# A change to a kernel

A Trainium2 kernel in Tile for eight cores. Each change is traced through the code before it is run; then its result is given, and at the end why.

## The inputs

From the reference program:

~~~python
D_MODEL = 1024
BATCH = 1
SEQ = 512
DEPTH = 2
N_META = 16
GRID_W = 64
N_HEADS = 8
N_KV_HEADS = 2
HEAD_DIM = 128
GQA_GROUP = N_HEADS // N_KV_HEADS
ATTN_WIDTH = N_HEADS * HEAD_DIM
KV_WIDTH = N_KV_HEADS * HEAD_DIM
ROT_HALF = HEAD_DIM // 2
ROPE_THETA = 10000.0
Q_BLOCK = 128
F_GROUPS = 4
F_GROUP_DIM = 128
F_WIDTH = F_GROUPS * F_GROUP_DIM
N_BRANCH = 2
IN_WIDTH = 2 * F_WIDTH + 2 * ATTN_WIDTH + 2 * KV_WIDTH + N_BRANCH * D_MODEL
EPS = 1e-6
kernel_name = "hybrid_fnet_axialgqa_gated_encoder"
_drawn_inputs = setup_float32
def setup_float32(seed: int = 0) -> dict:
    key = jax.random.key(0)
    ks = jax.random.split(key, 12)
    f32 = jnp.float32
    x = jax.random.normal(ks[0], (BATCH, SEQ, D_MODEL), f32)
    meta_tokens = jax.random.normal(ks[1], (N_META, D_MODEL), f32)
    norm_g = 1.0 + 0.02 * jax.random.normal(ks[2], (DEPTH, D_MODEL), f32)
    w_in = jax.random.normal(ks[3], (DEPTH, D_MODEL, IN_WIDTH), f32) * D_MODEL ** -0.5
    b_gate = 0.02 * jax.random.normal(ks[4], (DEPTH, N_BRANCH * D_MODEL), f32)
    q_norm_g = 1.0 + 0.02 * jax.random.normal(ks[5], (DEPTH, HEAD_DIM), f32)
    k_norm_g = 1.0 + 0.02 * jax.random.normal(ks[6], (DEPTH, HEAD_DIM), f32)
    w_fmix = jax.random.normal(ks[7], (DEPTH, F_GROUPS, F_GROUP_DIM, F_GROUP_DIM), f32) * F_GROUP_DIM ** -0.5
    w_fproj = jax.random.normal(ks[8], (DEPTH, F_WIDTH, D_MODEL), f32) * F_WIDTH ** -0.5
    w_aproj = jax.random.normal(ks[9], (DEPTH, ATTN_WIDTH, D_MODEL), f32) * ATTN_WIDTH ** -0.5
    w_out = jax.random.normal(ks[10], (DEPTH, D_MODEL, D_MODEL), f32) * D_MODEL ** -0.5
    return {"x": x, "meta_tokens": meta_tokens, "norm_g": norm_g, "w_in": w_in, "b_gate": b_gate,
            "q_norm_g": q_norm_g, "k_norm_g": k_norm_g, "w_fmix": w_fmix, "w_fproj": w_fproj,
            "w_aproj": w_aproj, "w_out": w_out}
def setup_float32(seed=0):
    import zlib
    import numpy as np
    out = dict(_drawn_inputs(seed))
    spreads = {}
    factors = {'norm_g': 5.81, 'b_gate': 8.0, 'q_norm_g': 8.0, 'k_norm_g': 8.0}
    for name, (base, spread) in spreads.items():
        noise = np.random.default_rng([zlib.crc32(name.encode()), seed]).standard_normal(out[name].shape)
        drawn = base * np.exp(spread * noise) if base else spread * noise
        out[name] = __import__('jax').numpy.asarray(drawn.astype(out[name].dtype))
    for name, factor in factors.items():
        out[name] = (out[name] * factor).astype(out[name].dtype)
    return out
def setup_inputs():
    return {k: jnp.asarray(v).astype(jnp.bfloat16) for k, v in setup_float32(0).items()}
~~~

## The kernel

This version passes the check below.

~~~python
import numpy as np
from concourse import mybir
import concourse.bass as bass
AF = mybir.ActivationFunctionType
ALU = mybir.AluOpType
AX = mybir.AxisListType
fp16 = mybir.dt.float16
bf16 = mybir.dt.bfloat16
f32 = mybir.dt.float32
NC = 8
T = 66
S = 528
SH = 265
KD = 8
EPS = 1e-6
GROUPS = [list(range(8))]
def input_shard_spec():
    eight = ("core_a", "core_b", "hbm")
    return {"x": (None, eight, None), "meta_tokens": (eight, None)}
def _positions():
    ref = np.zeros((NC, T), np.int64)
    for r in range(NC):
        ref[r, :64] = 16 + 64 * r + np.arange(64)
        ref[r, 64:] = 2 * r + np.arange(2)
    return ref
def _constants():
    ref = _positions()
    flat = ref.reshape(-1)
    tok = flat - 16
    row = np.where(tok >= 0, tok // 64, 0).astype(np.float64)
    col = np.where(tok >= 0, tok % 64, 0).astype(np.float64)
    inv = 10000.0 ** (-np.arange(0, 64, 2) / 64.0)
    ang = np.zeros((128, S))
    for d in range(128):
        ang[d] = (row if d < 64 else col) * inv[d % 32]
    full = np.stack([np.cos(ang), np.sin(ang)], axis=1).astype(np.float32)
    own = np.ascontiguousarray(full.reshape(128, 2, NC, T).transpose(0, 2, 1, 3))
    rot = np.zeros((128, 128), np.float16)
    for d in range(128):
        if d % 64 < 32:
            rot[d + 32, d] = -1.0
        else:
            rot[d - 32, d] = 1.0
    order = np.concatenate([ref[:, :64].reshape(-1), ref[:, 64:].reshape(-1)])
    where = {int(v): i for i, v in enumerate(flat)}
    rows = np.array([where[int(v)] for v in order])
    ph = 2 * np.pi * ((flat[:, None] * np.arange(SH)[None, :]) % S) / S
    cm = (np.cos(ph) / np.sqrt(S))[rows].astype(np.float16)
    sm = (np.sin(ph) / np.sqrt(S))[rows].astype(np.float16)
    dd = np.arange(128)
    phd = 2 * np.pi * ((dd[:, None] * dd[None, :]) % 128) / 128
    sc = 0.5 / np.sqrt(128)
    csd = np.zeros((128, 2, 128), np.float16)
    for h in range(2):
        csd[:, h, :64] = np.cos(phd)[:, 64 * h:64 * h + 64] * sc
        csd[:, h, 64:] = -np.sin(phd)[:, 64 * h:64 * h + 64] * sc
    eye = np.eye(128, dtype=np.float16)
    eye_bf = (np.eye(128, dtype=np.uint16) * 0x3F80).view(np.float16)
    pack = np.concatenate([eye_bf, eye, rot, csd.reshape(128, 256)], axis=1)
    return pack, full.astype(np.float16), own, cm, sm
def kernel(tc, ins, outs):
    nc = tc.nc
    x, meta = ins["x"], ins["meta_tokens"]
    w_in, out = ins["w_in"], outs[0]
    pack_n, full_n, own_n, cm_n, sm_n = _constants()
    pack_d, full_d, own_d = nc.inline_tensor(pack_n, name="pack_c"), nc.inline_tensor(full_n, name="rope_c"), nc.inline_tensor(own_n, name="ropeown_c")
    cm_d, sm_d = nc.inline_tensor(cm_n, name="cm_c"), nc.inline_tensor(sm_n, name="sm_c")
    i32 = mybir.dt.int32
    from contextlib import ExitStack
    with ExitStack() as es:
        wp = es.enter_context(tc.sbuf_pool(name="weights", bufs=1))
        sb = es.enter_context(tc.sbuf_pool(name="work", bufs=1))
        pt_pool = es.enter_context(tc.sbuf_pool(name="prob", bufs=2))
        ps2 = es.enter_context(tc.psum_pool(name="ps2", bufs=2))
        ps1 = es.enter_context(tc.psum_pool(name="ps1", bufs=4))
        def big():
            return ps2.tile([128, 2, 512], f32, name="big")
        def small(shape, dt=f32):
            return ps1.tile(shape, dt, name="small")
        def after(inst, earlier):
            tc.add_manual_dep(inst.ins, earlier.ins.name, mybir.DependencyInfo(mybir.DependencyClass.Sync, mybir.DependencyReason.DATA), reason="order of transfers")
        def queued(inst, earlier):
            tc.add_manual_dep(inst.ins, earlier.ins.name, mybir.DependencyInfo(mybir.DependencyClass.NoSync, mybir.DependencyReason.DATA), reason="issue order")
        issued = []
        gate = []
        def dma(out, in_, kb, window=1024):
            d = nc.sync.dma_start(out=out, in_=in_)
            if gate:
                after(d, gate.pop())
                del issued[:-1]
                issued[0] = (issued[0][0], 0)
            room = window - kb
            for e, sz in reversed(issued):
                room -= sz
                if room < 0:
                    after(d, e)
                    break
            if issued:
                queued(d, issued[-1][0])
            issued.append((d, kb))
            return d
        pack = wp.tile([128, 640], fp16, name="pack")
        xo = sb.tile([T, 1024], bf16, name="xo")
        dma(xo[0:64, :], x[0], 0)
        nc.gpsimd.dma_start(out=xo[64:66, :], in_=meta[:, :])
        nc.scalar.dma_start(out=pack[:], in_=pack_d[:, :])
        vec = sb.tile([16, 128], bf16, name="vec")
        vec2 = sb.tile([8, 128], bf16, name="vec2")
        nc.scalar.dma_start(out=vec[0:16, :], in_=ins["norm_g"][:, :].rearrange("l (k p) -> (l k) p", p=128))
        one = sb.tile([128, 1], f32, name="one")
        nc.vector.memset(one[:], 0.0)
        tc.keep_in_program_order(nc.scalar.activation(one[:], one[:], AF.Sqrt))
        ropeo = wp.tile([128, 2, T], f32, name="ropeo")
        nc.gpsimd.dma_start(out=ropeo[:], in_=own_d[:, bass.ds(nc.gpsimd.partition_id(), 1)].rearrange("p o i t -> p (o i) t"))
        nc.scalar.dma_start(out=vec2[0:2, :], in_=ins["q_norm_g"][:, :])
        nc.scalar.dma_start(out=vec2[2:4, :], in_=ins["k_norm_g"][:, :])
        idb = pack[:, 0:128].bitcast(bf16)
        id16, rot = pack[:, 128:256], pack[:, 256:384]
        csd = pack[:, 384:640].rearrange("p (h c) -> p h c", h=2)
        W = [dict(), dict()]
        def load_cols(l, nm, start, n, step=256, tag=None, window=1024):
            t = wp.tile([128, KD, n], bf16, name=f"{nm}{l}", tag=tag or f"{nm}{l}")
            v = w_in[l][:, bass.ds(start, n)].rearrange("(k p) c -> p k c", p=128)
            st = min(KD, max(1, step * 4 // n))
            for a in range(0, KD, st):
                dma(t[:, a:a + st], v[:, a:a + st], st * n // 4, window)
            W[l][nm] = t
        def load_rows(l, nm, src, kt, tag=None):
            t = wp.tile([128, kt, 1024], bf16, name=f"{nm}{l}", tag=tag or f"{nm}{l}")
            v = src[l].rearrange("(k p) c -> p k c", p=128)
            for a in range(kt):
                dma(t[:, a:a + 1], v[:, a:a + 1], 256)
            W[l][nm] = t
        load_cols(0, "k", 2048, 256, window=9999)
        w_q0 = wp.tile([128, KD, 1024], bf16, name="q0", tag="aprojB")
        q0_v = w_in[0][:, 1024:2048].rearrange("(k p) c -> p k c", p=128)
        q0_loads = [dma(w_q0[:, :, 256 * a:256 * a + 256], q0_v[:, :, 256 * a:256 * a + 256], 512, 9999) for a in range(4)]
        pid = nc.sync.partition_id()
        load_cols(0, "fv", pid * 64, 64, window=9999)
        load_cols(0, "v", 2304, 256, window=9999)
        for ll in range(2):
            dma(vec2[4 + 2 * ll:6 + 2 * ll, :], ins["b_gate"][ll, bass.ds(pid * 256, 256)].rearrange("(b c) -> b c", c=128), 1)
        cm = wp.tile([128, 4, SH], fp16, name="cm")
        sm = wp.tile([128, 4, SH], fp16, name="sm")
        cm5 = wp.tile([128, SH], fp16, name="cm5")
        sm5 = wp.tile([128, SH], fp16, name="sm5")
        nc.gpsimd.memset(cm5[:], 0.0)
        nc.gpsimd.memset(sm5[:], 0.0)
        rope = wp.tile([128, 2, S], fp16, name="rope")
        def load_layer_a(l):
            if l == 1:
                load_cols(l, "k", 2048, 256)
                load_cols(l, "v", 2304, 256)
                load_cols(l, "q", pid * 128 + 1024, 128)
                dma(rope[:], full_d[:, :, :], 264)
            if l == 0:
                for t, t5, d in ((cm, cm5, cm_d), (sm, sm5, sm_d)):
                    dma(t[:], d[0:512, :].rearrange("(j p) s -> p j s", p=128), 265)
                    dma(t5[0:16, :], d[512:528, :], 8)
        def load_layer_a2(l):
            if l == 1:
                load_cols(l, "ag", pid * 128 + 2560, 128)
                load_cols(l, "fv", pid * 64, 64)
            load_cols(l, "gt", pid * 256 + 3584, 256)
            if l == 0:
                load_cols(l, "fg", 512, 512)
            t = wp.tile([128, 4, 128], bf16, name=f"fmix{l}")
            dma(t[:], ins["w_fmix"][l].rearrange("g c d -> c g d"), 128)
            W[l]["fmix"] = t
        def load_layer_b(l):
            if l == 1:
                load_cols(l, "fg", 512, 512)
            load_rows(l, "fproj", ins["w_fproj"], 4, tag="fproj")
            load_rows(l, "aproj", ins["w_aproj"], 8, tag="aproj" + "AB"[l])
            load_rows(l, "wout", ins["w_out"], 8, tag="wout")
        onesd = wp.tile([128, 128], bf16, name="onesd")
        nc.vector.memset(onesd[:], 1.0 / 128)
        onesf = wp.tile([128, 128], f32, name="onesf")
        nc.vector.memset(onesf[:], 1.0 / 128)
        onesn = wp.tile([128, 128], bf16, name="onesn")
        nc.vector.memset(onesn[:], 1.0 / 1024)
        mir = wp.tile([128, 1], f32, name="mir")
        nc.vector.memset(mir[0:64], 1.0)
        nc.vector.memset(mir[64:128], -1.0)
        epst = wp.tile([128, 1], f32, name="epst")
        nc.vector.memset(epst[:], EPS)
        def rsqrt(src, shape, nm, pool, bias=None, out=None):
            y = pool.tile(shape, f32, name=nm + "y")
            bias = epst[0:shape[0]] if bias is None else bias
            keep_sq["a"] = nc.scalar.activation(y[:], src, AF.Sqrt, bias=bias)
            z = y if out is None else out
            nc.vector.reciprocal(z[:], y[:])
            return z
        keep_sq = {}
        def table(func, behind):
            a = nc.scalar.activation(one[:], one[:], func)
            queued(a, behind)
            return a
        def exchange(dst, src, stream=None, behind=None, **kw):
            return exchange_n([(dst, src, kw)], stream, behind)
        def exchange_n(parts, stream=None, behind=None, later=()):
            dsts = [p[0] for p in parts] + [p[0] for p in later]
            with tc.collective(replica_groups=GROUPS, shared_outs=dsts, sems=2 if later else 1, stream=stream) as cc:
                sets = [(list(parts), cc.sems[0])] + ([(list(later), cc.sems[1])] if later else [])
                incs = []
                for some, sem in sets:
                    inc = 0
                    for i, (dst, src, kw) in enumerate(some):
                        inc += cc.remote_dma_broadcast_einops(dst, src, remote_sem=sem, **kw)
                        if i == 0 and behind is not None:
                            after(cc.last_trigger, behind)
                    incs.append(inc)
                for (some, sem), inc in zip(sets, incs):
                    cc.wait_inc(sem, inc, acquire=[p[0] for p in some])
                return cc.last_trigger
        ones1 = wp.tile([T, 128], f32, name="ones1")
        nc.vector.memset(ones1[:], 1.0)
        wrm = sb.tile([128, 512], bf16, name="wrm", tag="gsend")
        nc.vector.memset(wrm[:], 0.0)
        def keep_clock(n, cols=512):
            p = big()
            for _ in range(n):
                nc.tensor.matmul(p[:, 0, 0:cols], wrm[:, 0:128], wrm[:, 0:cols], start=True, stop=True)
        keep_clock(7)
        start = big()
        hp = start[:, 0].bitcast(bf16)[:, 0:KD * T].rearrange("p (k t) -> p k t", k=KD)
        vp = start[:, 0].bitcast(bf16)[:, 576:592]
        nc.tensor.transpose(vp, vec[:], idb[0:16, 0:16])
        vt = wp.tile([128, 16], f32, name="vt")
        nc.vector.tensor_copy(vt[:], vp)
        for k in range(KD):
            nc.tensor.transpose(hp[:, k, :], xo[:, k * 128:(k + 1) * 128], idb[0:T, 0:T])
        keep_clock(6, 256)
        rotf = wp.tile([128, 128], f32, name="rotf")
        nc.gpsimd.tensor_copy(rotf[:], rot)
        idf = wp.tile([128, 128], f32, name="idf")
        nc.gpsimd.tensor_copy(idf[:], id16)
        vp2 = start[:, 0].bitcast(bf16)[:, 600:604]
        nc.tensor.transpose(vp2, vec2[0:4, :], idb[0:4, 0:4])
        vt2 = wp.tile([128, 4], f32, name="vt2")
        nc.vector.tensor_copy(vt2[:], vp2)
        qg = wp.tile([128, 2], f32, name="qg")
        nc.vector.tensor_scalar(qg[:], vt2[:, 0:2], 128.0 ** -0.5, None, ALU.mult)
        kg = vt2[:, 2:4]
        kcs = wp.tile([128, 2, 2, T], f32, name="kcs")
        for ll in range(2):
            nc.gpsimd.tensor_scalar(kcs[:, ll], ropeo[:], kg[:, ll:ll + 1], None, ALU.mult)
        qcs = wp.tile([128, 2, T], f32, name="qcs")
        nc.gpsimd.tensor_scalar(qcs[:], ropeo[:], qg[:, 0:1], None, ALU.mult)
        bgt = wp.tile([128, 4], f32, name="bgt")
        h = sb.tile([128, KD, T], f32, name="h0", tag="hA")
        hsrc = hp
        for l in range(2):
            precise = l == 0
            w = W[l]
            ng = vt[:, 8 * l:8 * l + 8]
            hs = sb.tile([128, KD, T], bf16, name="hs")
            hg = sb.tile([128, KD, T], f32, name="hg")
            xh = sb.tile([128, KD, T], fp16, name="xh")
            halves = (slice(0, 4), slice(4, 8))
            for sl in halves:
                nc.vector.tensor_tensor(hg[:, sl], hsrc[:, sl], ng[:, sl].unsqueeze(2).to_broadcast([128, 4, T]), ALU.mult)
            if precise:
                xgh = sb.tile([128, KD, T], bf16, name="xgh")
                xgl = sb.tile([128, KD, T], bf16, name="xgl")
                for sl in halves:
                    nc.scalar.copy(xgh[:, sl], hg[:, sl])
                for sl in halves:
                    nc.vector.tensor_tensor(xgl[:, sl], hg[:, sl], xgh[:, sl], ALU.subtract)
            for sl in halves:
                nc.scalar.activation(hs[:, sl], hsrc[:, sl], AF.Square)
            msp = start[:, 1, 0:T] if precise else small([128, T])[:]
            for k in range(KD):
                nc.tensor.matmul(msp, onesn[:], hs[:, k, :], start=k == 0, stop=k == KD - 1)
            def normalize():
                if precise:
                    nc.gpsimd.tensor_tensor(xh[:], hg[:], rsall[:, 0:T].unsqueeze(1).to_broadcast([128, KD, T]), ALU.mult)
                else:
                    rs = rsqrt(msp, [128, T], "rs", sb)
                    for sl in halves:
                        nc.vector.tensor_tensor(xh[:, sl], hg[:, sl], rs[:].unsqueeze(1).to_broadcast([128, 4, T]), ALU.mult)
            if precise:
                msx = start[0:T, 0, 400:401]
                for k in range(KD):
                    nc.tensor.matmul(msx, hs[:, k, :], onesn[:, 0:1], start=k == 0, stop=k == KD - 1)
                tx = sb.tile([T, 3], f32, name="tx")
                e2t = sb.tile([T, 1], f32, name="e2t")
                nc.vector.tensor_scalar(e2t[:], msx, EPS, EPS * EPS, ALU.mult, ALU.add)
                nc.scalar.activation(tx[:, 0:1], msx, AF.Sqrt, bias=epst[0:T])
                e2d = sb.tile([128, 64], bf16, name="e2d")
                nc.vector.tensor_scalar(e2d[:], msp[:, 0:64], EPS, EPS * EPS, ALU.mult, ALU.add)
                e2 = sb.tile([128, NC, 2], bf16, name="e2")
                nc.vector.tensor_scalar(e2[:], msp[:, 64:66].unsqueeze(1).to_broadcast([128, NC, 2]), EPS, EPS * EPS, ALU.mult, ALU.add)
            else:
                normalize()
            parts_own = [xgh, xgl] if precise else [xh]
            xa2 = [sb.tile([128, NC, 4, T], fp16, name=f"xa{i}") for i in range(2)]
            if not precise:
                rows = [(xa2[i][:], xh[:, 4 * i:4 * i + 4], dict(repeat="R p k t -> S p R k t")) for i in range(2)]
                gate.append(exchange_n(rows[:1], later=rows[1:]))
                load_layer_a2(1)
                load_layer_b(1)
            def xat(k, r0, r1, t0=0, t1=T):
                return xa2[k // 4][:, r0:r1, k % 4, t0:t1]
            if l == 1:
                keep_clock(10)
            kbig = big() if precise else None
            kps = kbig[:, 1, 0:132].rearrange("p (h t) -> p h t", h=2) if precise else small([128, 2, T])[:]
            for hd in range(2):
                n = 0
                for src in parts_own:
                    for k in range(KD):
                        nc.tensor.matmul(kps[:, hd, :], w["k"][:, k, hd * 128:hd * 128 + 128], src[:, k, :],
                                         start=n == 0, stop=n == KD * len(parts_own) - 1)
                        n += 1
            def v_proj():
                vps = kbig[0:T, 1, 256:512] if precise else small([T, 256])[:]
                for k in range(KD):
                    nc.tensor.matmul(vps, xh[:, k, :], w["v"][:, k, :], start=k == 0, stop=k == KD - 1)
                for hd in range(2):
                    vsrc = vps[:, hd * 128:hd * 128 + 128].unsqueeze(1).to_broadcast([T, 4, 128])
                    vc = nc.scalar.copy(vsend[:, 4 * hd:4 * hd + 4, :], vsrc)
                    if precise:
                        queued(vc, hi_done)
            sdt = f32 if precise else bf16
            ones_s = onesf if precise else onesd
            ksq = sb.tile([128, 2, T], sdt, name=f"ksq{l}", tag="ksq")
            nc.scalar.activation(ksq[:], kps, AF.Square)
            pdt = f32 if precise else fp16
            ka = sb.tile([128, 2, 2, T], pdt, name=f"ka{l}", tag="ka")
            for i in range(2):
                nc.vector.tensor_tensor(ka[:, i], kps, kcs[:, l, i:i + 1, :].to_broadcast([128, 2, T]), ALU.mult)
            kaux = kbig[:, 0] if precise else small([128, 264])[:]
            kr = kaux[:, 0:132].rearrange("p (h t) -> p h t", h=2)
            if precise:
                for hd in range(2):
                    nc.tensor.matmul(kaux[0:T, 140 + hd:141 + hd], ksq[:, hd, :], onesf[:, 0:1], start=True, stop=True)
                nc.tensor.matmul(kr, idf[:], ka[:, 0], start=True, stop=False)
                kms_mm = nc.tensor.matmul(kr, rotf[:], ka[:, 1], start=False, stop=True)
                nc.scalar.activation(tx[:, 1:3], kaux[0:T, 140:142], AF.Sqrt, bias=e2t[:])
                ty = sb.tile([T, 3], f32, name="ty")
                nc.vector.reciprocal(ty[:], tx[:])
                dg = sb.tile([T, 3, T], f32, name="dg")
                nc.vector.tensor_tensor(dg[:], idf[0:T, 0:T].unsqueeze(1).to_broadcast([T, 3, T]), ty[:].unsqueeze(2).to_broadcast([T, 3, T]), ALU.mult)
                col_mm = nc.tensor.matmul(kaux[:, 144:342], ones1[:], dg[:].rearrange("p a t -> p (a t)"), start=True, stop=True)
                rsall = sb.tile([128, 3 * T], f32, name="rsall")
                nc.scalar.copy(rsall[:], kaux[:, 144:342])
                krs = rsall[:, T:].rearrange("p (h t) -> p h t", h=2)
                normalize()
            else:
                kms = kaux[:, 132:264].rearrange("p (h t) -> p h t", h=2)
                nc.tensor.matmul(kms, ones_s[:], ksq[:], start=True, stop=True)
                nc.tensor.matmul(kr, id16, ka[:, 0], start=True, stop=False)
                nc.tensor.matmul(kr, rot, ka[:, 1], start=False, stop=True)
                krs = rsqrt(kms, [128, 2, T], "krs", sb)[:]
            nk = 2 if precise else 1
            kf = sb.tile([128, 2, T], f32, name="kf")
            ksend = sb.tile([128, NC, nk, T], fp16, name=f"ksend{l}", tag="ksend")
            nc.vector.tensor_tensor(kf[:], kr, krs, ALU.mult)
            for hd in range(2):
                bsrc = kf[:, hd, :].unsqueeze(1).to_broadcast([128, 4, T])
                nc.scalar.copy(ksend[:, 4 * hd:4 * hd + 4, 0, :], bsrc)
                if precise:
                    nc.vector.tensor_tensor(ksend[:, 4 * hd:4 * hd + 4, 1, :], bsrc, ksend[:, 4 * hd:4 * hd + 4, 0, :], ALU.subtract)
            kT = sb.tile([128, NC, nk, T], fp16, name=f"kT{l}", tag="kT")
            vsend = sb.tile([T, NC, 128], fp16, name="vsend")
            va = sb.tile([128, 4, 128], fp16, name="va")
            v5 = sb.tile([128, 128], fp16, name=f"v5{l}", tag="v5")
            nc.gpsimd.memset(v5[:], 0.0)
            k_parts = [(kT[:], ksend[:], dict(rearrange="R p S i t -> S p R i t"))]
            v_parts = [(va[:], vsend[0:64], dict(rearrange="R (j p) S f -> S (R p) j f", sizes=dict(j=4, p=16))),
                       (v5[112:128], vsend[64:66], dict(rearrange="R p S f -> S (R p) f"))]
            if precise:
                exchange_n(k_parts, stream="kv")
            else:
                v_proj()
                exchange_n(k_parts, stream="kv", later=v_parts)
            qh = sb.tile([128, S], fp16, name="qh")
            qrs = sb.tile([128, 5 if precise else 4], f32, name=f"qrs{l}")
            if precise:
                qs_ = sb.tile([128, 2, NC, 64], fp16, name="qs_")
                qsm = sb.tile([128, NC, 4], fp16, name="qsm")
                sqs, qros, qas = {}, {}, {}
                qsqm = sb.tile([128, NC, 2], bf16, name="qsqm")
                chunks = [(0, 4), (4, 2), (6, 2)]
                qps = {}
                for c0, cn in chunks:
                    qp = small([128, cn, T])
                    for i in range(cn):
                        n = 0
                        for src in parts_own:
                            for k in range(KD):
                                c = (c0 + i) * 128
                                mi = nc.tensor.matmul(qp[:, i, :], w_q0[:, k, c:c + 128], src[:, k, :], start=n == 0, stop=n == 2 * KD - 1)
                                if n == 0 and c0 + i == 1:
                                    queued(mi, kms_mm)
                                if n == 0 and c0 + i == 4:
                                    queued(mi, col_mm)
                                n += 1
                    qps[c0] = qp
                for c0, cn in chunks:
                    qp = qps[c0]
                    hds = slice(c0, c0 + cn)
                    qsq = sb.tile([128, cn, 64], bf16, name=f"qsq{c0}")
                    nc.scalar.activation(qsq[:], qp[:, :, 0:64], AF.Square)
                    nc.scalar.activation(qsqm[:, hds], qp[:, :, 64:66], AF.Square)
                    qa = sb.tile([128, 2, cn, T], f32, name=f"qa{c0}")
                    for i in range(2):
                        nc.vector.tensor_tensor(qa[:, i], qp[:], qcs[:, i:i + 1, :].to_broadcast([128, cn, T]), ALU.mult)
                    qas[c0] = qa
                    for i in range(cn):
                        sqs[c0 + i] = qsq[:, i]
                def rotate(c0, cn):
                    hds = slice(c0, c0 + cn)
                    qro = small([128, cn, T])
                    nc.tensor.matmul(qro[:], idf[:], qas[c0][:, 0], start=True, stop=False)
                    nc.tensor.matmul(qro[:], rotf[:], qas[c0][:, 1], start=False, stop=True)
                    hd_ = nc.scalar.copy(qs_[:, 0, hds, :], qro[:, :, 0:64])
                    nc.vector.tensor_tensor(qs_[:, 1, hds, :], qro[:, :, 0:64], qs_[:, 0, hds, :], ALU.subtract)
                    qros[c0] = (qro, hds)
                    return hd_
                rotate(*chunks[0])
                qms = start[:, 1, 128:152]
                for e in range(2):
                    rows = slice(64 * e, 64 * e + 64)
                    for hh in range(8):
                        nc.tensor.matmul(qms[rows, hh:hh + 1], e2d[:], onesd[:, 0:1], start=True, stop=False)
                        nc.tensor.matmul(qms[rows, hh:hh + 1], sqs[hh], onesd[:, 0:1], start=False, stop=True)
                nc.tensor.matmul(qms[:, 8:24], onesd[:], e2[:].rearrange("p r t -> p (r t)"), start=True, stop=False)
                nc.tensor.matmul(qms[:, 8:24], onesd[:], qsqm[:].rearrange("p r t -> p (r t)"), start=False, stop=True)
                rotate(*chunks[1])
                hi_done = rotate(*chunks[2])
                qr = rsqrt(qms, [128, 24], "qr", sb, bias=0.0)
                q_sq = keep_sq["a"]
                qtm = sb.tile([128, NC, 2], f32, name="qtm")
                for qro, hds in qros.values():
                    nc.vector.tensor_tensor(qtm[:, hds], qro[:, :, 64:66], qr[:, 8 + 2 * hds.start:8 + 2 * hds.stop].rearrange("p (r t) -> p r t", t=2), ALU.mult)
                nc.vector.tensor_copy(qsm[:, :, 0:2], qtm[:])
                nc.vector.tensor_tensor(qsm[:, :, 2:4], qtm[:], qsm[:, :, 0:2], ALU.subtract)
                qm_ = sb.tile([128, 2, NC, 2], fp16, name="qm_")
                rsT = sb.tile([128, NC], f32, name="rsT")
                qTm = sb.tile([128, NC, 4], fp16, name="qTm")
                qT = sb.tile([128, 2, NC, 64], fp16, name="qT")
                rows = [(xa2[i][:], xh[:, 4 * i:4 * i + 4], dict(repeat="R p k t -> S p R k t")) for i in range(2)]
                exchange_n(rows, stream="side", behind=q0_loads[-1])
                tq = exchange_n([(qT[:, 0], qs_[:, 0], dict(rearrange="R p S t -> S p R t")),
                            (qT[:, 1], qs_[:, 1], dict(rearrange="R p S t -> S p R t"))], later=[
                            (rsT[:], qr[:, 0:8], dict(rearrange="R p S -> S p R")),
                            (qTm[:], qsm[:], dict(rearrange="R p S i -> S p R i"))])
                v_proj()
                exchange_n(v_parts, stream="kv")
                hc = nc.scalar.copy(h[:], hp)
                queued(hc, hi_done)
                table(AF.Exp, hc)
                keep_clock(8, 256)
                load_cols(0, "ag", pid * 128 + 2560, 128)
                gate.append(tq)
                load_layer_a(0)
                load_layer_a2(0)
                load_layer_b(0)
                load_layer_a(1)
                qtile = lambda i, j: qT[:, i, 2 * j:2 * j + 2, :].rearrange("p r t -> p (r t)") if j < 4 else qm_[:, i].rearrange("p r t -> p (r t)")
            def f_gate():
                fgp = small([128, 4, T])
                for c in range(4):
                    for k in range(KD):
                        nc.tensor.matmul(fgp[:, c, :], w["fg"][:, k, c * 128:c * 128 + 128], xh[:, k, :], start=k == 0, stop=k == KD - 1)
                fth = sb.tile([128, 4, T], f32, name="fth")
                nc.scalar.activation(fth[:], fgp[:], AF.Tanh, scale=0.5)
                sfg = sb.tile([128, 4, T], f32, name="sfg")
                nc.vector.scalar_tensor_tensor(sfg[:], fth[:], 1.0, fgp[:], ALU.add, ALU.mult)
                return sfg
            def mixing():
                mm = sb.tile([128, NC, 128], fp16, name="mm")
                for half in range(2):
                    mp = small([128, 4, 128])
                    for i in range(4):
                        r = half * 4 + i
                        nc.tensor.matmul(mp[:, i, :], csd[:, r % 2, :], w["fmix"][:, r // 2, :], start=True, stop=True)
                    keep["mm_copy"] = nc.scalar.copy(mm[:, half * 4:half * 4 + 4, :], mp[:])
                return mm
            def project(wt, behind=None):
                res = [small([128, 264]) for _ in range(2)]
                for kh in range(2):
                    for a in range(2):
                        for k in range(4 * kh, 4 * kh + 4):
                            mi = nc.tensor.matmul(res[a][:].rearrange("p (r t) -> p r t", r=4), wt[:, k, :], xat(k, 4 * a, 4 * a + 4), start=k == 0, stop=k == KD - 1)
                            if behind is not None and a == 0 and k == 0:
                                queued(mi, behind)
                return res
            keep = {}
            def fill_own():
                keep["sfg"] = f_gate()
                keep["mm"] = mixing()
            if not precise:
                qp2 = project(w["q"])
                g1 = qg[:, l:l + 1]
                qsq = sb.tile([128, S], bf16, name="qsqb", tag="qa0")
                qa = sb.tile([128, 2, S], fp16, name="qab", tag="qa4")
                qms = small([128, 4])
                for a, qp in enumerate(qp2):
                    cs = slice(264 * a, 264 * a + 264)
                    by = lambda v: v.rearrange("p (r t) -> p r t", r=4)
                    nc.scalar.activation(by(qsq[:, 256 * a:256 * a + 256]), by(qp[:])[:, :, 0:64], AF.Square)
                    for i in range(2):
                        nc.vector.scalar_tensor_tensor(qa[:, i, cs], qp[:], g1, rope[:, i, cs], ALU.mult, ALU.mult)
                    qro = small([128, 264])
                    nc.tensor.matmul(qro[:], id16, qa[:, 0, cs], start=True, stop=False)
                    nc.tensor.matmul(qro[:], rot, qa[:, 1, cs], start=False, stop=True)
                    nc.scalar.copy(by(qh[:, 256 * a:256 * a + 256]), by(qro[:])[:, :, 0:64])
                for j in range(4):
                    nc.tensor.matmul(qms[:, j:j + 1], qsq[:, 128 * j:128 * j + 128], onesd[:, 0:1], start=True, stop=True)
                rsqrt(qms[:], [128, 4], "qrs", sb, out=qrs)
                table(AF.Exp, keep_sq["a"])
                qtile = lambda i, j: qh[:, 128 * j:128 * j + 128]
            sag = sb.tile([128, NC, T], f32, name="sag")
            u = sb.tile([128, 5, 64], fp16, name="u")
            gsend = sb.tile([128, NC, 2, T], fp16, name="gsend")
            gr = sb.tile([128, NC, 2, T], fp16, name="gr")
            pqr = sb.tile([128, NC, T], fp16, name="pqr")
            def fill_ag():
                ath = sb.tile([128, S], f32, name="ath")
                for a, p in enumerate(project(w["ag"], keep["s"])):
                    cs = slice(264 * a, 264 * a + 264)
                    th = nc.scalar.activation(ath[:, cs], p[:], AF.Tanh, scale=0.5)
                    queued(th, keep["exp"])
                    nc.vector.scalar_tensor_tensor(sag[:, 4 * a:4 * a + 4, :].rearrange("p r t -> p (r t)"), ath[:, cs], 1.0, p[:], ALU.add, ALU.mult)
            def fill_fval():
                nc.vector.memset(u[:, 4, :], 0.0)
                xm = sb.tile([128, KD, NC, 2], fp16, name="xm")
                for i in range(2):
                    nc.vector.tensor_copy(xm[:, 4 * i:4 * i + 4].rearrange("p k r t -> p r k t"), xa2[i][:, :, :, 64:66])
                fvp = small([128, 5, 64])
                for i in range(4):
                    for k in range(KD):
                        for e in range(2):
                            nc.tensor.matmul(fvp[64 * e:64 * e + 64, i, :], xat(k, 2 * i + e, 2 * i + e + 1, 0, 64).rearrange("p r t -> p (r t)"), w["fv"][:, k, :], start=k == 0, stop=k == KD - 1)
                for k in range(KD):
                    nc.tensor.matmul(fvp[0:16, 4, :], xm[:, k].rearrange("p r t -> p (r t)"), w["fv"][:, k, :], start=k == 0, stop=k == KD - 1)
                nc.scalar.copy(u[:, 0:4, :], fvp[:, 0:4, :])
                nc.scalar.copy(u[0:16, 4, :], fvp[0:16, 4, :])
            def fill_dft():
                pq = sb.tile([128, NC, T], fp16, name="pq", tag="xgl")
                pqp = small([128, SH])
                for j in range(5):
                    for half, (m4, m5) in enumerate(((cm, cm5), (sm, sm5))):
                        mvt = m4[:, j, :] if j < 4 else m5[:]
                        nc.tensor.matmul(pqp[64 * half:64 * half + 64, :], u[:, j, :], mvt, start=j == 0, stop=j == 4)
                nc.scalar.activation(pq[:, 4:8, 0:64], pqp[:, 256:0:-1].rearrange("p (r t) -> p r t", t=64), AF.Copy, scale=mir[:])
                nc.scalar.copy(pq[:, 0:3, 0:64], pqp[:, 16:208].rearrange("p (r t) -> p r t", t=64))
                nc.vector.tensor_copy(pq[:, 3, 0:57], pqp[:, 208:265])
                nc.vector.tensor_scalar(pq[:, 3, 57:64], pqp[:, 263:256:-1], mir[:], None, ALU.mult)
                nc.vector.tensor_copy(pq[:, :, 64:66], pqp[:, 0:16].rearrange("p (r t) -> p r t", t=2))
                exchange(pqr[:], pq[:], stream="side", rearrange="R p S t -> S p R t")
            def send_gates():
                exchange(gr[:], gsend[:], stream="side", rearrange="R p S b t -> S p R b t")
            def fill_gate(b):
                if b == 0 and l == 0:
                    vp3 = small([128, 8], bf16)
                    nc.tensor.transpose(vp3[:], vec2[:], idb[0:8, 0:8])
                    nc.vector.tensor_scalar(bgt[:], vp3[:, 4:8], 0.5, None, ALU.mult)
                for a, p in enumerate(project(w["gt"][:, :, 128 * b:128 * b + 128])):
                    keep["gate"] = nc.scalar.activation(gsend[:, 4 * a:4 * a + 4, b, :], p[:].rearrange("p (r t) -> p r t", r=4), AF.Tanh,
                                         scale=0.5, bias=bgt[:, 2 * l + b:2 * l + b + 1])
                if b == 1:
                    send_gates()
            og = sb.tile([128, NC, T], fp16, name="og")
            if l == 1:
                nc.gpsimd.memset(og[:, :, 64:66], 0.0)
            tiles = [128, 128, 128, 128, 16]
            def scores(j):
                n = tiles[j]
                sp = big()
                spf = sp[:].rearrange("p a c -> p (a c)")
                terms = [(0, 0)] + ([(1, 0), (0, 1)] if precise else [])
                pieces = [(256 + 256 * a, lambda ki, a=a: kT[:, :, ki, 32 * a:32 * a + 32].rearrange("p r (j t) -> p j r t", j=2), 256) for a in range(2)]
                pieces.append((768, lambda ki: kT[:, :, ki, 64:66], 16))
                for at, mvf, wd in pieces:
                    for i, (qi, ki) in enumerate(terms):
                        o = spf[0:n, at:at + wd]
                        o = o.rearrange("p (j r t) -> p j r t", j=2, r=NC) if wd == 256 else o.rearrange("p (r t) -> p r t", r=NC)
                        keep["s"] = nc.tensor.matmul(o, qtile(qi, j), mvf(ki), start=i == 0, stop=i == len(terms) - 1)
                return spf
            def probs(j, spf, hook=None):
                n = tiles[j]
                sv = spf[0:n, 256:784]
                nm = pt_pool.tile([128, 1], f32, name="nm")
                nc.vector.tensor_reduce(nm[0:n], sv, AX.X, ALU.max, negate=True)
                if hook:
                    hook()
                nb = pt_pool.tile([128, 1], f32, name="nb")
                nc.vector.tensor_tensor(nb[0:n], nm[0:n], qrs[0:n, j:j + 1], ALU.mult)
                pr = pt_pool.tile([128, S], fp16, name="pr")
                sm_ = pt_pool.tile([128, 1], f32, name="sm_")
                keep["exp"] = nc.scalar.activation(pr[0:n], sv, AF.Exp, bias=nb[0:n], scale=qrs[0:n, j:j + 1], accum_out=sm_[0:n])
                rc = pt_pool.tile([128, 1], f32, name="rc")
                nc.vector.reciprocal(rc[0:n], sm_[0:n])
                nc.vector.tensor_scalar(pr[0:n], pr[0:n], rc[0:n], 0.5, ALU.mult, ALU.mult)
                return pr
            def query_scales():
                for e in range(2):
                    ps = slice(64 * e, 64 * e + 64)
                    nc.vector.tensor_copy(qrs[ps, 0:4], rsT[ps].rearrange("p (j e) -> p e j", e=2)[:, e])
                nc.vector.memset(qrs[:, 4:5], 1.0)
                nc.vector.tensor_copy(qm_[:].rearrange("p i r t -> p r i t"), qTm[:].rearrange("p r (i t) -> p r i t", i=2))
            def transposes(j, pr):
                n = tiles[j]
                ptp = small([128, 5, 128], fp16)
                for kj, at in enumerate((0, 128, 256, 384, 400)):
                    nc.tensor.transpose(ptp[:, kj, 0:n], pr[0:n, at:at + 128], id16[0:n, 0:n])
                return ptp
            def values(j, ptp):
                n = tiles[j]
                pt = pt_pool.tile([128, 5, 128], fp16, name="pt")
                nc.scalar.copy(pt[:, :, 0:n], ptp[:, :, 0:n])
                op = small([128, 128])
                for kj in range(5):
                    nc.tensor.matmul(op[:, 0:n], va[:, kj, :] if kj < 4 else v5[:], pt[:, kj, 0:n], start=kj == 0, stop=kj == 4)
                dst = (slice(2 * j, 2 * j + 2), slice(0, 64)) if j < 4 else (slice(0, 8), slice(64, 66))
                nr = 2 if j < 4 else NC
                nc.vector.tensor_tensor(og[:, dst[0], dst[1]], op[:, 0:n].rearrange("p (r t) -> p r t", r=nr), sag[:, dst[0], dst[1]], ALU.mult)
            if l == 0:
                order = [0, 1, 4, 2, 3]
                fills = [fill_fval, fill_dft, lambda: fill_gate(0), lambda: fill_gate(1), None]
            else:
                order = [0, 1, 2, 3]
                fills = [lambda: (fill_fval(), fill_dft()), lambda: fill_gate(0), lambda: fill_gate(1), None]
            nxt = probs(order[0], scores(order[0]), query_scales if l == 0 else None)
            fill_ag()
            for i, j in enumerate(order):
                pr = nxt
                last = i + 1 == len(order)
                if not last:
                    sp_n = scores(order[i + 1])
                ptp = transposes(j, pr)
                if not last:
                    nxt = probs(order[i + 1], sp_n)
                if fills[i]:
                    fills[i]()
                values(j, ptp)
            ogr = sb.tile([128, NC, T], fp16, name="ogr")
            exchange(ogr[:], og[:], rearrange="R p S t -> S p R t")
            fill_own()
            sfg, mm = keep["sfg"], keep["mm"]
            if l == 0:
                table(AF.Sqrt, keep["mm_copy"])
            yp = small([128, 4, T])
            for g in range(4):
                for i in range(2):
                    nc.tensor.matmul(yp[:, g, :], mm[:, 2 * g + i, :], pqr[:, 2 * g + i, :], start=i == 0, stop=i == 1)
            fm = sb.tile([128, 4, T], fp16, name="fm")
            nc.vector.tensor_tensor(fm[:], yp[:], sfg[:], ALU.mult)
            def own_project(wt, src, kt, half):
                p = small([128, 4, T])
                for i in range(4):
                    c = half * 4 + i
                    for k in range(kt):
                        nc.tensor.matmul(p[:, i, :], wt[:, k, c * 128:c * 128 + 128], src[:, k, :], start=k == 0, stop=k == kt - 1)
                return p
            grf = gr[:].rearrange("p r b t -> p (r b) t")
            mt1 = sb.tile([128, KD, T], f32, name="mt1", tag="hg")
            mt2 = sb.tile([128, KD, T], f32, name="mt2", tag="qs_")
            m = sb.tile([128, KD, T], fp16, name="m", tag="xgh")
            for half in range(2):
                s4 = slice(4 * half, 4 * half + 4)
                yf = own_project(w["fproj"], fm, 4, half)
                nc.vector.scalar_tensor_tensor(mt1[:, s4], grf[:, s4], 1.0, yf[:], ALU.add, ALU.mult)
            for half in range(2):
                s4 = slice(4 * half, 4 * half + 4)
                ya = own_project(w["aproj"], ogr, 8, half)
                nc.vector.scalar_tensor_tensor(mt2[:, s4], grf[:, slice(8 + 4 * half, 12 + 4 * half)], 1.0, ya[:], ALU.add, ALU.mult)
                nc.vector.tensor_tensor(m[:, s4], mt1[:, s4], mt2[:, s4], ALU.add)
            if l == 0:
                hn = sb.tile([128, KD, T], f32, name="h1", tag="hB")
                for half in range(2):
                    s4 = slice(4 * half, 4 * half + 4)
                    dl = own_project(w["wout"], m, 8, half)
                    nc.vector.scalar_tensor_tensor(hn[:, s4], dl[:], 0.5, h[:, s4], ALU.mult, ALU.add)
                h = hsrc = hn
        hb = sb.tile([128, KD, T], bf16, name="hb", tag="hA")
        fa = wp.tile([64, 2, NC, 512], bf16, name="fa", tag="aprojA")
        fo = sb.tile([64, 2, 512], bf16, name="fo", tag="xh")
        for half in range(2):
            s4 = slice(4 * half, 4 * half + 4)
            dl = own_project(w["wout"], m, 8, half)
            nc.vector.scalar_tensor_tensor(hb[:, s4], dl[:], 0.5, h[:, s4], ALU.mult, ALU.add)
            p = small([64, 4, 128], bf16)
            for k in range(4):
                nc.tensor.transpose(p[:, k, :], hb[:, half * 4 + k, 0:64], idb[:])
            nc.scalar.copy(fo[:, half, :], p[:].rearrange("p k c -> p (k c)"))
            exchange(fa[:, half], fo[:, half], stream=("side", None)[half], repeat="R p c -> S p R c")
            nc.sync.dma_start(out=out[0].rearrange("(r p) (s c) -> s p r c", p=64, s=2)[half], in_=fa[:, half])
~~~

## The check

Each version is built for the chip and then run in the instruction-level simulator with its race detector on. The run must end, and the outputs must be finite and agree with the reference within bounds. A version can fail by a data race, a semaphore race, a deadlock, NaN or inf, wrong values, a read of memory that it has not written, or a refusal by the build. The simulator fills memory that was never written with NaN and refuses most reads of bytes that still belong to an earlier tile. Tile gives a tile its slot at its first write; tiles of one tag take their slots in the order in which the code first writes them, while other ready work may be reordered; a deadlock over slots is found when the kernel is built.

## Change 1, to the kernel above

~~~diff
--- before.py
+++ after.py
@@ -103,7 +103,7 @@
         xo = sb.tile([T, 1024], bf16, name="xo")
         dma(xo[0:64, :], x[0], 0)
         nc.gpsimd.dma_start(out=xo[64:66, :], in_=meta[:, :])
-        nc.scalar.dma_start(out=pack[:], in_=pack_d[:, :])
+        dma(pack[:], pack_d[:, :], 0)
         vec = sb.tile([16, 128], bf16, name="vec")
         vec2 = sb.tile([8, 128], bf16, name="vec2")
         nc.scalar.dma_start(out=vec[0:16, :], in_=ins["norm_g"][:, :].rearrange("l (k p) -> (l k) p", p=128))
@@ -217,10 +217,12 @@
         nc.vector.memset(ones1[:], 1.0)
         wrm = sb.tile([128, 512], bf16, name="wrm", tag="gsend")
         nc.vector.memset(wrm[:], 0.0)
-        def keep_clock(n, cols=512):
+        def keep_clock(n, cols=512, behind=None):
             p = big()
-            for _ in range(n):
-                nc.tensor.matmul(p[:, 0, 0:cols], wrm[:, 0:128], wrm[:, 0:cols], start=True, stop=True)
+            for i in range(n):
+                mi = nc.tensor.matmul(p[:, 0, 0:cols], wrm[:, 0:128], wrm[:, 0:cols], start=True, stop=True)
+                if i == 0 and behind is not None:
+                    queued(mi, behind)
         keep_clock(7)
         start = big()
         hp = start[:, 0].bitcast(bf16)[:, 0:KD * T].rearrange("p (k t) -> p k t", k=KD)
@@ -271,7 +273,7 @@
                 nc.scalar.activation(hs[:, sl], hsrc[:, sl], AF.Square)
             msp = start[:, 1, 0:T] if precise else small([128, T])[:]
             for k in range(KD):
-                nc.tensor.matmul(msp, onesn[:], hs[:, k, :], start=k == 0, stop=k == KD - 1)
+                msp_mm = nc.tensor.matmul(msp, onesn[:], hs[:, k, :], start=k == 0, stop=k == KD - 1)
             def normalize():
                 if precise:
                     nc.gpsimd.tensor_tensor(xh[:], hg[:], rsall[:, 0:T].unsqueeze(1).to_broadcast([128, KD, T]), ALU.mult)
@@ -303,7 +305,7 @@
             def xat(k, r0, r1, t0=0, t1=T):
                 return xa2[k // 4][:, r0:r1, k % 4, t0:t1]
             if l == 1:
-                keep_clock(10)
+                keep_clock(16, 256, msp_mm)
             kbig = big() if precise else None
             kps = kbig[:, 1, 0:132].rearrange("p (h t) -> p h t", h=2) if precise else small([128, 2, T])[:]
             for hd in range(2):
~~~

### Trace

1. The diff, hunk by hunk.
   - Hunk 1: the `pack` load moves from `nc.scalar.dma_start` to `dma(pack[:], pack_d[:, :], 0)`. It touches the sync queue, the list `issued`, and 128 x 640 fp16.
   - Hunk 2: `keep_clock` gains `behind`. Its first matmul may get a NoSync edge. It touches `wrm` (work pool, bufs=1, `tag="gsend"`) and one `big` tile (ps2, bufs=2).
   - Hunk 3: `msp_mm` names the last matmul of the mean-square loop, rebound for every k and every l.
   - Hunk 4: at l == 1, `keep_clock(10)` becomes `keep_clock(16, 256, msp_mm)`.

2. Hunk 1, the helper. `issued` holds one entry, xo with kb 0, and `gate` is empty. `room = 1024 - 0`, then minus 0, so no `after` is added. `queued(d, issued[-1][0])` orders the issue behind xo's load on the same queue. The next call, `load_cols(0, "k", ...)`, queues behind pack. Its window of 9999 is never exhausted by kb 0. Source and destination are both fp16, so there is no cast, and the Trainium skill asks for the software path for cast or accumulate. `pack` is written before its first reader, `nc.tensor.transpose(vp, vec[:], idb[0:16, 0:16])`, and Tile generates the semaphore. Nothing is left open here.

3. Hunk 4, operand shapes. `p[:, 0, 0:256]` is 1 KiB of a 2 KiB bank, and `wrm[:, 0:128]` with `wrm[:, 0:256]` are bf16 inside [128, 512]. Each matmul has start=True and stop=True. Nobody reads `p`. The operands are legal. The calls `keep_clock(7)`, `keep_clock(6, 256)` and `keep_clock(8, 256)` pass no `behind`, so `mi` is only assigned there.

4. Hunk 3, the name. At l == 1, `msp_mm` is the k = 7 matmul of layer 1's loop, which reads `hs[:, 7, :]`. The edge runs from an earlier-traced instruction to a later one on the same engine, so the two do not form a cycle between themselves. The question is what else hangs on the warm-up matmuls.

5. Who owns the bytes of `wrm`? `wrm = sb.tile([128, 512], bf16, name="wrm", tag="gsend")` shares its tag with `gsend = sb.tile([128, NC, 2, T], fp16, name="gsend")`, whose default tag is its name. The pool has bufs=1, so there is one slot. The order of first writes is: wrm (memset), gsend of layer 0 (the tanh in `fill_gate(0)`), gsend of layer 1. Layer 0's gsend gets the slot only when wrm is released, and that release depends on every access to wrm. The last accesses to wrm are the matmuls of `keep_clock` at l == 1, traced after layer 0's gsend.

6. Does that already lock up before the change? Without `behind`, layer 1's warm-up matmuls need only wrm's contents and a `big` slot. By hand in layer 0, with order [0, 1, 4, 2, 3], the big tiles are written by scores(0), (1), (4), (2), (3), and then by the warm-up tile.
   - scores(3) takes the slot freed by probs(4). That needs a `pr` buffer, freed by transposes(0).
   - The warm-up tile takes the slot freed by probs(2), which needs the `pr` buffer freed by transposes(1).
   - The small tiles in order around there are: ptp(4); then `vp3` and two project tiles in `fill_gate(0)`; then op(4), ptp(2) and so on.
   - The two project tiles sit waiting for their tanh into gsend. scores(3) and probs(2) need no small tile after them.

   So the warm-up matmuls could float ahead into the middle of layer 0's attention. wrm was then released, and gsend of layer 0 received the slot. The old version was therefore free of a cycle only because those matmuls had no data dependence on layer 1.

7. With the change, the chain is followed from the first warm-up matmul backwards.
   - `queued(mi, behind)`: the i = 0 matmul must come after `msp_mm` of layer 1.
   - `msp_mm` reads `hs`, written by `nc.scalar.activation(hs[:, sl], hsrc[:, sl], AF.Square)`, where `hsrc = hn`, layer 0's result.
   - `hn` is written by `scalar_tensor_tensor(hn[:, s4], dl[:], 0.5, h[:, s4], ...)`, where `dl` comes from `m`.
   - `m` adds mt1 and mt2, both of which read `grf`, a view of `gr`.
   - `gr` is filled by `exchange(gr[:], gsend[:], stream="side", ...)` in `send_gates`, which reads layer 0's `gsend`.
   - `gsend` of layer 0 is first written by the tanh in `fill_gate(0)`, which needs the one slot of tag "gsend".
   - That slot is held by wrm until all its readers have been placed, the sixteen layer 1 warm-up matmuls included.

   The chain closes on itself.

8. Could the edge be too weak to matter, since it is NoSync? It carries no semaphore, but it is an ordering edge on TensorE's queue and the scheduler must place `msp_mm` first. The remaining edges are true data edges and a slot release. TensorE matmuls complete in program order by the Trainium skill, and a matmul issued after one that waits for ever never runs. Dropping the semaphore therefore does not open the cycle.

9. Could the other fifteen matmuls escape? They overwrite the same `p[:, 0, 0:256]` and follow i = 0 as writes to the same tile. Even if they ran early, i = 0 alone still reads wrm and holds the release. Could wrm lose its slot with a reader outstanding? The release waits on all accessors, so a stale read (another tile's data) is not what results. Could gsend use another buffer? `sb` has bufs=1, so no.

10. Remaining places. Layer 0's `msp_mm` is never used as `behind`. `kbig` is None at l == 1, so the next big tile is layer 1's scores(0). That tile comes behind the warm-up tile anyway, which adds no separate fault. No SBUF or PSUM allocation grows.

11. Weighing. Hunk 1 is harmless. The deciding fault is certain on every schedule: the layer 1 warm-up matmuls wait for layer 0's output, layer 0's output waits for gsend's slot, and the slot waits for those matmuls. Such a slot cycle is found while the kernel is built, ahead of any simulation. The forecast is a deadlock.

Verdict before the run: it deadlocks (chance of passing: 4 in 100).

### Result

The version deadlocked.

~~~text
concourse.bass_interp.DeadlockException: Deadlock detected!
Tile v51_1340 (needed by I-1341, InstMemset from kernel.py::371) is waiting for a slot of tag 'v5' of pool 'work' (bufs=1); all of that tag's slots are held by v50_308.
Tile og_1410 (needed by I-1411, InstMemset from kernel.py::571) is waiting for a slot of tag 'og' (without tag= or offset=, a tile's tag is its name) of pool 'work' (bufs=1); all of that tag's slots are held by og_625.
Tile gsend_622 (needed by I-890, InstActivation from kernel.py::565) is waiting for a slot of tag 'gsend' (without tag= or offset=, a tile's tag is its name) of pool 'work' (bufs=1); all of that tag's slots are held by wrm_163.
Tile small_953 (needed by I-954, InstMatmult from kernel.py::620) is waiting for a slot of tag 'small' (without tag= or offset=, a tile's tag is its name) of pool 'ps1' (bufs=4); all of that tag's slots are held by small_872, small_873, small_927, small_928.
If the tiles on a line above must be live at the same time, raise bufs= for their tag or give some of them another tag.
Core 0, ins I-949, InstRemoteDMABroadcastHostgenTriggerAnt from kernel.py::209 deadlocked waiting for instruction I-945, InstActivation from kernel.py::565 to complete in instruction I-949
Core 0, ins I-949, InstRemoteDMABroadcastHostgenTriggerAnt from kernel.py::209 deadlocked waiting for instruction I-890, InstActivation from kernel.py::565 to complete in instruction I-949
Core 0, ins I-950, InstRemoteWaitInc from kernel.py::214 deadlocked waiting for instruction I-949, InstRemoteDMABroadcastHostgenTriggerAnt from kernel.py::209 to complete in instruction I-950
Core 0, ins I-955, InstMatmult from kernel.py::620 deadlocked waiting for instruction I-954, InstMatmult from kernel.py::620 to start in instruction I-955
Core 0, ins I-956, InstMatmult from kernel.py::620 deadlocked waiting for instruction I-955, InstMatmult from kernel.py::620 to start in instruction I-956
Core 0, ins I-959, InstTensorTen
~~~

## Trying a fix

Steps 5 and 7 found this fault. The message's `gsend_622`, needed by I-890, waits for the one slot of tag `gsend`, held by `wrm_163`. A repair can separate the slots of those two tiles; an own tag for `wrm` keeps the new edge and the other hunks.

~~~diff
--- before.py
+++ after.py
@@ -216,5 +216,5 @@
         ones1 = wp.tile([T, 128], f32, name="ones1")
         nc.vector.memset(ones1[:], 1.0)
-        wrm = sb.tile([128, 512], bf16, name="wrm", tag="gsend")
+        wrm = sb.tile([128, 512], bf16, name="wrm")
         nc.vector.memset(wrm[:], 0.0)
         def keep_clock(n, cols=512, behind=None):
~~~

Layer 0's `gsend` no longer waits for `wrm`, so the layer 1 warm-up matmuls may wait for `msp_mm` without closing a cycle. The new tag takes 1024 bytes per partition; a count of the tiles gives roughly 190,000 bytes of about 208 KiB, so space should suffice. The other waiting tiles look like followers of the gate. The next `big` tile is layer 1's first scores, already behind these matmuls. A second hidden fault is the small remaining risk. Chance of passing: 92 in 100.

The patched version passed the check.

The pass confirms that the shared slot closed the cycle and that nothing fatal hid behind it; it was not run on a chip. The patch cures the fault for the check and keeps every hunk. It gives up 1,024 bytes per partition, since `wrm` no longer reuses `gsend`'s slot. The byte total was not printed by the run, which shows only that the tiles fit. The `pack` hunk was not tested alone.

## Why change 1 failed

The check's text gives one half of the rule: a tile gets its slot at its first write. The trace's steps 5 and 9 rest on the other half, how Tile releases a tile: a held slot is free only when every access to its holder is done.

The kernel before the change had the same shared tag. It was protected because its layer 1 warm-up matmuls had no edge to layer 1 and could run during layer 0.

On a chip. The build stops while the instructions are being ordered, so no program exists and nothing reaches a chip.

The trace in hindsight. The forecast of a deadlock was right. Steps 5 and 7 are the deciding ones and hold: the message confirms the shared slot, and the pass with that slot split and the edge kept confirms that the cycle ran through it. The printed part of the message does not reach `msp_mm`.

Step 8's doubt, whether a NoSync edge is strong enough to block, is settled: together with the shared slot it is. Step 9's doubt, whether the slot could be released with a reader outstanding, is settled too: it stayed held.

Step 6's account of why the earlier version was free of the cycle rests on the printed tile order and fits its pass, but its exact schedule was not shown.

To carry over. When an ordering edge, NoSync included, is added to an instruction that reads or writes a tile whose slot a later tile of the same tag must wait for, follow the edge backwards and check that nothing on the way needs that later tile. With bufs=1 that is the very next tile of the tag.
